# A change to a kernel

A Trainium2 kernel in raw Bass. Each change is traced through the code before it is run; then its result is given, and at the end why.

## The inputs

From the reference program:

~~~python
D_MODEL = 1024
BATCH = 1
SEQ = 2048
DEPTH = 1
DEC_BATCH = 8
DEC_SEQ = 8
PAST_LEN = 2048
PAGE_SIZE = 128
HEAD_DIM = 64
N_HEADS = D_MODEL // HEAD_DIM
N_HEADS_A = N_HEADS // 2
N_HEADS_B = N_HEADS - N_HEADS_A
D_A = N_HEADS_A * HEAD_DIM
D_B = N_HEADS_B * HEAD_DIM
N_IN = 3 * D_A + 3 * D_B + N_HEADS_A
_SPLITS = (D_A, 2 * D_A, 3 * D_A, 3 * D_A + D_B, 3 * D_A + 2 * D_B, 3 * D_A + 3 * D_B)
ROPE_DIM = HEAD_DIM // 4
ROPE_THETA = 500000.0
D_FF = 4 * D_MODEL
DILATED_PAIRS = ((128, 1), (512, 4), (2048, 16))
WIN_MAX = 2048
MAX_DIL = 16
Q_BLOCK = 128
RMS_EPS = 1e-6
NEG_INF = -1e30
FORGET_BIAS = 8.0
kernel_name = 'hybrid_fox_dilated_decoder_step'
_drawn_inputs = setup_inputs
def setup_inputs(seed: int = 0) -> dict:
    key = jax.random.key(seed)
    ks = jax.random.split(key, 20)
    n_pages = PAST_LEN // PAGE_SIZE
    n_used = DEC_BATCH * n_pages
    n_pool = n_used + n_used // 4
    wb = min(WIN_MAX, PAST_LEN)
    nrm = jax.random.normal
    f32 = jnp.float32
    return {
        'x_prompt': nrm(ks[0], (BATCH, SEQ, D_MODEL), f32),
        'x_sample': nrm(ks[1], (DEC_BATCH, DEC_SEQ, D_MODEL), f32),
        'cache_k': nrm(ks[2], (DEPTH, n_pool, PAGE_SIZE, N_HEADS_A, HEAD_DIM), f32),
        'cache_v': nrm(ks[3], (DEPTH, n_pool, PAGE_SIZE, N_HEADS_A, HEAD_DIM), f32),
        'cache_logf': jax.nn.log_sigmoid(FORGET_BIAS + 0.5 * nrm(ks[4], (DEPTH, n_pool, PAGE_SIZE, N_HEADS_A), f32)),
        'state_win_k': nrm(ks[5], (DEPTH, DEC_BATCH, wb, N_HEADS_B, HEAD_DIM), f32),
        'state_win_v': nrm(ks[6], (DEPTH, DEC_BATCH, wb, N_HEADS_B, HEAD_DIM), f32),
        'page_table': jax.random.permutation(ks[7], n_pool)[:n_used].reshape(DEC_BATCH, n_pages).astype(jnp.int32),
        'g_attn': 1.0 + 0.02 * nrm(ks[8], (DEPTH, D_MODEL), f32),
        'w_in': nrm(ks[9], (DEPTH, D_MODEL, N_IN), f32) * D_MODEL ** -0.5,
        'b_f': FORGET_BIAS + 0.1 * nrm(ks[10], (DEPTH, N_HEADS_A), f32),
        'g_qa': 1.0 + 0.02 * nrm(ks[11], (DEPTH, HEAD_DIM), f32),
        'g_ka': 1.0 + 0.02 * nrm(ks[12], (DEPTH, HEAD_DIM), f32),
        'g_qb': 1.0 + 0.02 * nrm(ks[13], (DEPTH, HEAD_DIM), f32),
        'g_kb': 1.0 + 0.02 * nrm(ks[14], (DEPTH, HEAD_DIM), f32),
        'w_o': nrm(ks[15], (DEPTH, D_MODEL, D_MODEL), f32) * D_MODEL ** -0.5,
        'g_mlp': 1.0 + 0.02 * nrm(ks[16], (DEPTH, D_MODEL), f32),
        'w_up': nrm(ks[17], (DEPTH, D_MODEL, D_FF), f32) * D_MODEL ** -0.5,
        'w_down': nrm(ks[18], (DEPTH, D_FF, D_MODEL), f32) * D_FF ** -0.5,
    }
def setup_inputs(seed=0):
    import zlib
    import numpy as np
    out = dict(_drawn_inputs(seed))
    spreads = {}
    factors = {'cache_logf': 8.0,
     'g_attn': 2.923,
     'g_qa': 8.0,
     'g_ka': 3.126,
     'g_qb': 8.0,
     'g_kb': 2.927,
     'g_mlp': 3.181}
    for name, (base, spread) in spreads.items():
        noise = np.random.default_rng([zlib.crc32(name.encode()), seed]).standard_normal(out[name].shape)
        drawn = base * np.exp(spread * noise) if base else spread * noise
        out[name] = __import__('jax').numpy.asarray(drawn.astype(out[name].dtype))
    for name, factor in factors.items():
        out[name] = (out[name] * factor).astype(out[name].dtype)
    return out
~~~

## The kernel

This version passes the check below. Parts that the changes do not touch are left out, as marked.

~~~python
import itertools
from contextlib import ExitStack
import numpy as np
import concourse.bass as bass
from concourse import mybir
F32 = mybir.dt.float32
F32R = mybir.dt.float32r
BF16 = mybir.dt.bfloat16
I32 = mybir.dt.int32
ALU = mybir.AluOpType
ACT = mybir.ActivationFunctionType
AX_X = mybir.AxisListType.X
ds = bass.ds
P = 128
D_MODEL = 1024
SEQ = 2048
DEC_BATCH = 8
DEC_SEQ = 8
# ... lines 19 to 24 left out
KC = D_MODEL // P
TILES = SEQ // P
N_TILES = TILES + 1
ROWS = N_TILES * P
N_SAMPLE = DEC_BATCH * DEC_SEQ
# ... lines 30 to 32 left out
FBLK = 256
class Phase:
# ... lines 35 to 46 left out
    def ps(self, name, shape, dt=F32):
        return self.ctx.enter_context(self.nc.psum_tensor(f"{self.name}_{name}", shape, dt))
# ... lines 49 to 55 left out
def load_constants(nc, c, dram):
    with Phase(nc, "const") as ph:
        loaded = ph.sem("loaded")
# ... lines 59 to 64 left out
        def _(sp):
            pairs = [(c["ident"][:, :], dram["ident"]), (c["mask"][:, :], dram["mask"]),
                     (c["upto"][:, :], dram["upto"])]
            for dst, src in pairs:
                sp.dma_start(dst, src).then_inc(loaded, 16)
            sp.wait_ge(loaded, 16 * len(pairs))
            sp.wait_ge(ones_set, 1)
PASS_COLS = 2 * D_G
W_COLS = PASS_COLS + N_FA
def project(nc, c, dram, fox_in):
    w_in = dram["w_in"]
# ... lines 76 to 81 left out
    with Phase(nc, "proj") as ph:
        w_in_slot = ph.sb("w_raw", [P, 2, W_COLS])
        w_hi = [[ph.sb(f"w_hi{k}", [P, W_COLS], F32R) for k in range(KC)],
                [fox_in["w"][:, k, :] for k in range(2)] + [ph.sb(f"w_hi1{k}", [P, W_COLS], F32R) for k in range(2, KC)]]
        w_lo = [[ph.sb(f"w_lo{j}{k}", [P, W_COLS], F32R) for k in range(KC)] for j in range(2)]
# ... lines 87 to 120 left out
        w_split = ph.sem("w_split")
# ... lines 122 to 127 left out
        hi_done = ph.sem("hi_done")
# ... lines 129 to 131 left out
        product = ph.sem("product")
# ... lines 133 to 167 left out
        def w_arrived(eng, p, k):
            if p == 0:
                eng.wait_ge(w_loaded[k % W_SLOTS], 16 * 2 * (k // W_SLOTS + 1))
            else:
                eng.wait_ge(w_loaded[0], 16 * (2 * -(-KC // W_SLOTS) + KC * (p - 1) + 1 + k))
# ... lines 173 to 175 left out
        def _(sp):
# ... lines 177 to 185 left out
            def keep_xt(i, j):
                n, slot, _use = at(0, i, j)
                sp.wait_ge(hi_done, n + 1)
# ... lines 189 to 192 left out
            def load_xt(p, i, j):
                n, slot, _use = at(p, i, j)
                sp.wait_ge(product, n + 1)
# ... lines 196 to 214 left out
            sp.sem_inc(x_turned, 2)
            sp.sem_inc(squared, 2)
            for slot in range(2):
                sp.sem_inc(z_sent[slot], 32)
                sp.sem_inc(zt_sent[slot], 32)
# ... lines 220 to 225 left out
            for k in range(4, KC):
                if k >= W_SLOTS:
                    sp.wait_ge(w_split, k - W_SLOTS + 1)
# ... lines 229 to 236 left out
            for i in range(0, PAIRS - 1):
# ... lines 238 to 241 left out
                sp.wait_ge(w_split, KC + i)
# ... lines 243 to 246 left out
            sp.wait_ge(w_split, KC + PAIRS - 1)
# ... lines 248 to 259 left out
            for p in (1, 2):
# ... lines 261 to 265 left out
                if p == 1:
                    sp.wait_ge(w_split, KC * 2)
# ... lines 268 to 271 left out
                for i in range(1, PAIRS - 1):
# ... lines 273 to 276 left out
                    if p == 1:
                        sp.wait_ge(w_split, KC * 2 + i)
# ... lines 279 to 282 left out
                if p == 1:
                    sp.wait_ge(w_split, KC * 2 + PAIRS - 1)
# ... lines 285 to 288 left out
                else:
                    for slot in range(2):
                        sp.wait_ge(zt_sent[slot], 32 + 32 * (TILES // 2))
# ... lines 292 to 302 left out
            for slot in range(2):
                sp.wait_ge(zt_sent[slot], 32 + 32 * TILES)
# ... lines 305 to 307 left out
        def _(act):
            def hi_w(p, k):
                w_arrived(act, p, k)
                act.activation(w_part(w_hi, p, k), w_raw[w_slot(p, k)][:, 0:width[p]],
                               ACT.Copy).then_inc(w_hi_done, 1)
            def hi_x(i, j):
# ... lines 314 to 319 left out
                act.wait_ge(product, n + 1)
                if use > 0:
                    act.wait_ge(xt_kept[slot], 32 * use)
                act.activation(x_hi[:, slot, :], xg[:, :], ACT.Copy).then_inc(hi_done, 1)
            def scale(p, i, j):
# ... lines 325 to 327 left out
                act.wait_ge(product, n + 3)
                act.wait_ge(z_sent[slot], 32 * (use + 1))
                by = rstd[:, ds(2 * i + j, 1)]
                if p == 0:
                    both = z_ps[slot][:, :].rearrange("p (b n) -> p b n", b=2)[:, :, 0:THIRD]
                    act.activation(z[:, slot, 0:2 * THIRD].rearrange("p (b n) -> p b n", b=2), both,
                                   ACT.Copy, scale=by).then_inc(z_out, 1)
                    act.wait_ge(fa_out, n + 3)
                    act.activation(z[:, slot, 2 * THIRD:PASS_COLS], t_ps[slot][:, 0:PASS_COLS - 2 * THIRD],
                                   ACT.Copy, scale=by).then_inc(z_out, 1)
                else:
                    for q in range(2):
                        act.activation(z[:, slot, q * D_G:(q + 1) * D_G], z_ps[slot][:, q * D_G:(q + 1) * D_G],
                                       ACT.Copy, scale=by).then_inc(z_out, 1)
# ... lines 342 to 347 left out
            def hi_zt(p, i, j):
# ... lines 349 to 351 left out
                act.activation(zt_hi[slot].bitcast(F32R), t_ps[slot][:, :], ACT.Copy).then_inc(zt_hi_done, 1)
            act.sem_inc(z_out, 4)
# ... lines 354 to 390 left out
        def _(pool):
            pool.sem_inc(lo_done, 1)
            pool.memset(minus_half[:, :], -0.5).then_inc(pool_set, 1)
            pool.wait_ge(pool_set, 1)
            def lo_x(i, j):
# ... lines 396 to 399 left out
                pool.wait_ge(hi_done, n + 1)
                pool.tensor_tensor(x_lo[:, slot, :], xg[:, :], x_hi[:, slot, :].bitcast(F32),
                                   ALU.subtract).then_inc(lo_done, 1)
# ... lines 403 to 446 left out
        def _(dve):
            def lo_w(p, k):
                dve.wait_ge(w_hi_done, KC * p + k + 1)
                dve.tensor_tensor(w_part(w_lo, p, k), w_raw[w_slot(p, k)][:, 0:width[p]],
                                  w_part(w_hi, p, k).bitcast(F32), ALU.subtract).then_inc(w_split, 1)
# ... lines 452 to 465 left out
            def forget(i, j):
                n, slot, _use = at(0, i, j)
                dve.wait_ge(rstd_done, n + 1)
                dve.wait_ge(product, n + 3)
# ... lines 470 to 485 left out
            def lo_zt(p, i, j):
                r, slot, _use = zt_at(p, i, j)
                dve.wait_ge(zt_hi_done, r + 1)
                dve.tensor_tensor(zt_lo[slot].bitcast(F32R), t_ps[slot][:, :], zt_hi[slot],
                                  ALU.subtract).then_inc(zt_lo_done, 1)
            dve.sem_inc(fa_out, 2)
            dve.sem_inc(hsum, 1)
            dve.sem_inc(zt_lo_done, 2)
# ... lines 494 to 560 left out
        def _(pe):
# ... lines 562 to 570 left out
            def products(p, i, j, first=False, between=None):
                n, slot, _use = at(p, i, j)
                if p == 0:
                    pe.wait_ge(hi_done, n + 1)
# ... lines 575 to 583 left out
                for k in range(KC):
# ... lines 585 to 587 left out
                    if first:
                        pe.wait_ge(w_split, KC * p + k + 1)
# ... lines 590 to 595 left out
                mm.then_inc(product, 1)
# ... lines 597 to 605 left out
            def sum_logf():
                pe.wait_ge(fa_out, 2 + N_TILES)
                pe.wait_ge(before_done, TILES)
# ... lines 609 to 614 left out
            pe.sem_inc(product, 2)
# ... lines 616 to 622 left out
            for p in (1, 2):
                pe.wait_ge(w_split, KC * (p + 1))
# ... lines 625 to 642 left out
LOW_BASE = [[k[0] for k in LOW_ORDER].index(m) for m in range(MACROS)] + [len(LOW_ORDER)]
# ... lines 644 to 675 left out
def load_fox_in(sp, dram, fox_in):
    for half in range(2):
        rows = slice(half * HD, (half + 1) * HD)
        sp.dma_start(fox_in["ka"][rows, :, :].bitcast(F32), turned_rows(dram, half, 0, True, 0, 0))\
            .then_inc(fox_in["loaded"], 16)
        sp.dma_start(fox_in["qa"][rows, :, :].bitcast(F32), turned_rows(dram, 0, 0, False, 0, 0))\
            .then_inc(fox_in["loaded"], 16)
    sp.dma_start(fox_in["decay"][:, :, :], dram["negc"][0:2, 0:Q_COLS].partition_broadcast(P))\
        .then_inc(fox_in["loaded"], 16)
FOX_IN = 5 * 16
def attend_fox(nc, c, dram, fox_in, dil_in, spare):
# ... lines 687 to 691 left out
    with Phase(nc, "fox") as ph:
# ... lines 693 to 733 left out
        added = ph.sem("added")
# ... lines 735 to 759 left out
        def ka_arrived(eng, p, x):
            n = MACROS * p + x
            if n == 0:
                eng.wait_ge(fox_in["loaded"], FOX_IN)
            else:
                eng.wait_ge(ka_loaded[n % KA_SLOTS], 32 * (n // KA_SLOTS + (n % KA_SLOTS > 0)))
        def queries_arrived(eng, p, m):
            if p == 0 and m == 0:
                eng.wait_ge(fox_in["loaded"], FOX_IN)
# ... lines 769 to 871 left out
        def _(pool):
# ... lines 873 to 881 left out
            for G in range(UNITS):
# ... lines 883 to 908 left out
                pool.sem_inc(added, 1)
        @block.scalar
        def _(act):
            def fetch_sums(n):
# ... lines 913 to 915 left out
                act.activation(den[:, n % 2, :], x_ps[0:HD + 1, :], ACT.Copy).then_inc(den_out, 1)
            def fetch_output(n):
# ... lines 918 to 920 left out
                act.activation(o_f[:, n % 2, :], o_ps[n % 2][:, :], ACT.Copy).then_inc(o_out, 1)
# ... lines 922 to 930 left out
            for G in range(UNITS + 6):
                if G < UNITS:
# ... lines 933 to 938 left out
                    if G >= 4:
                        act.wait_ge(pv, G - 3)
                        act.wait_ge(added, G - 3)
# ... lines 942 to 957 left out
        def _(dve):
            def largest(p, o):
# ... lines 960 to 963 left out
                if p == 0 and x == 0:
                    dve.wait_ge(fox_in["loaded"], FOX_IN)
# ... lines 966 to 1015 left out
        def _(pe):
# ... lines 1017 to 1085 left out
            def denominators(n):
                take_x()
                pe.wait_ge(added, last_unit(n) + 1)
# ... lines 1089 to 1148 left out
NS_DIL = len(DIL_STEPS)
FAR_END = [s for s, step in enumerate(DIL_STEPS) if step[0][0] == 16][-1] + 1
# ... lines 1151 to 1166 left out
def dilated_plan(pair):
    plan = [dict(low=[], turn=[]) for _ in range(NS_DIL)]
    for ahead in range(2):
        if pair + ahead == HEAD_PAIRS:
            continue
        if pair + ahead == 0:
            counts = [16] + [8] * 7
            first, done, turns = 0, LOW_BASE[1], [None, 0, 3, 7]
        else:
            counts = [80 * (k + 1) // 18 - 80 * k // 18 for k in range(18)]
            first, done, turns = -11, 0, [FAR_END - NS_DIL, FAR_END - NS_DIL + 1, 1, 6]
# ... lines 1178 to 1198 left out
def attend_dilated(nc, c, dram, dil_in, samp_in):
# ... lines 1200 to 1205 left out
    with Phase(nc, "dil") as ph:
# ... lines 1207 to 1241 left out
        added = ph.sem("added")
# ... lines 1243 to 1347 left out
        def _(pool):
# ... lines 1349 to 1360 left out
            for G in range(STEPS):
# ... lines 1362 to 1393 left out
                pool.sem_inc(added, 1)
        @block.scalar
        def _(act):
            def fetch_near(p, m):
# ... lines 1398 to 1400 left out
                act.activation(o_f[:, m * Q_COLS:(m + 1) * Q_COLS], o_ps[m % 2][:, :], ACT.Copy).then_inc(o_out, 1)
            def fetch_sums(n):
# ... lines 1403 to 1405 left out
                act.activation(den[:, n % 2, :], x_ps[0:HD + 1, :], ACT.Copy).then_inc(den_out, 1)
# ... lines 1407 to 1414 left out
            for G in range(STEPS + TAIL + 1):
                if G < STEPS:
# ... lines 1417 to 1422 left out
                    if G >= PT_N // 2:
                        act.wait_ge(pv, G - PT_N // 2 + 1)
                        act.wait_ge(added, G - PT_N // 2 + 1)
# ... lines 1426 to 1511 left out
        def _(pe):
# ... lines 1513 to 1586 left out
            def denominators(n):
                take_x()
                p, m = divmod(n, MACROS)
                pe.wait_ge(added, NS_DIL * p + (NS_DIL if m == MACROS - 1 else FAR_END))
# ... lines 1591 to 1654 left out
def turns_at(slot):
    first, rest = [], []
# ... lines 1657 to 1695 left out
def attend_samples(nc, c, dram, samp_in, spare, o_in, o_loaded):
    NUMBER, EMPTIED = turn_table()
    with Phase(nc, "samp") as ph:
# ... lines 1699 to 1728 left out
        after = ph.sb("after", [P, P])
# ... lines 1730 to 1849 left out
        def _(act):
# ... lines 1851 to 1862 left out
            def empty(x):
# ... lines 1864 to 1866 left out
                if what == "r":
                    act.wait_ge(turned, e + 1)
                    act.activation(r_hi[:, 4 * s2:4 * s2 + 4, :], src[:, :].rearrange("p (h m) -> p h m", m=P),
                                   ACT.Copy).then_inc(r_hi_done, 1)
# ... lines 1871 to 1873 left out
                if what == "k":
                    if G >= 2:
                        act.wait_ge(scored, G - 1)
                    act.activation(kT[:, s2, G % 2, :, t * P:(t + 1) * P],
                                   src[:, :].rearrange("p (j m) -> p j m", m=P), ACT.Copy).then_inc(emptied[0], 1)
                else:
# ... lines 1880 to 1882 left out
                    act.activation(pT[:, G % 2, 0:w], src[:, 0:w], ACT.Copy).then_inc(emptied[0], 1)
# ... lines 1884 to 1908 left out
            for slot in range(SLOTS):
# ... lines 1910 to 1918 left out
                if slot == LF_SLOT:
                    act.wait_ge(pick_loaded, 16)
                    act.activation(pick[:, :, :].rearrange("p i m -> p (i m)"), pick_in, ACT.Copy).then_inc(pick_set, 1)
# ... lines 1922 to 2069 left out
        def _(pe):
# ... lines 2071 to 2174 left out
            for k in range(2):
                for x in range(2):
                    for j in range(4):
                        mm = pe.transpose(t_ps[k][:, (4 * x + j) * N_SAMPLE:(4 * x + j + 1) * N_SAMPLE],
                                          staged[:, 2 * k + x, j * P:(j + 1) * P],
                                          c["ident"][0:N_SAMPLE, 0:N_SAMPLE])
# ... lines 2181 to 2183 left out
            for slot in range(SLOTS):
# ... lines 2185 to 2188 left out
                if 1 <= slot <= N_GROUPS:
                    scores(slot - 1)
                for x in b:
                    turn(x)
                if v is not None:
                    products(v, 0)
                for x in d:
# ... lines 2196 to 2201 stand in the diff
        o_hi = ph.sb("o_hi", [P, D_MODEL], F32R)
        o_lo = ph.sb("o_lo", [P, D_MODEL], F32R)
        h = ph.sb("h", [P, D_MODEL])
        hg = ph.sb("hg", [P, D_MODEL])
        w_raw = [(h, hg)[k // 2][:, k % 2 * D_G:(k % 2 + 1) * D_G] for k in range(4)]
        g_mlp = ph.sb("g_mlp", [P, KC])
        stat = ph.sb("stat", [P, 3])
        minus_half = ph.sb("minus_half", [P, 1])
        to_ps = ph.ps("to", [P, D_MODEL])
        th_ps = ph.ps("th", [P, D_MODEL])
        pr_ps = [ph.ps(f"pr{j}", [P, D_MODEL]) for j in range(2)]
        consts = ph.sem("consts")
        x_loaded = ph.sems("x_loaded")
        half_set = ph.sem("half_set")
        w_loaded = ph.sems("w_loaded", 4)
        w_hi_done = ph.sem("w_hi_done")
        w_split = ph.sem("w_split")
        o_turned = ph.sem("o_turned")
        o_hi_done = ph.sem("o_hi_done")
        o_lo_done = ph.sem("o_lo_done")
        product = ph.sem("product")
        added = ph.sem("added")
# ... lines 2224 to 2230 left out
        h_lo_done = ph.sem("h_lo_done")
        block = ph.block()
        rows_of = [min(P, SEQ + N_SAMPLE - (first + t) * P) for t in range(tiles)]
        @block.sync
        def _(sp):
            def load_o(t):
                if t >= 2:
                    sp.wait_ge(o_turned, t - 1)
                load_heads(sp, dram, o_in, o_loaded, rows_of[t], first, t)
# ... lines 2240 to 2243 left out
            if g == 1:
                sp.wait_ge(sent, 16 * GROUPS_T[0][1])
            for k in range(4):
                load_w(k)
            sp.dma_start(g_mlp[:, :], dram["g_mlp"]).then_inc(consts, 16)
            for k in range(4, 2 * KC):
                sp.wait_ge(w_split, k - 3)
                load_w(k)
# ... lines 2252 to 2258 stand in the diff
        def _(act):
            def hi_o(t):
                act.wait_ge(o_turned, t + 1)
                for q in range(2):
                    if t > 0:
                        act.wait_ge(product, 2 * t + q - 1)
                    half = slice(q * D_G, (q + 1) * D_G)
                    act.activation(o_hi[:, half], to_ps[:, half], ACT.Copy).then_inc(o_hi_done, 1)
            def hi_h(t):
                n = rows_of[t]
                act.wait_ge(hg_done, 2 * (t + 1))
                act.activation(h_hi[:, :, t * P:t * P + n], hg[:, :].rearrange("p (k m) -> p k m", m=P)[:, :, 0:n],
                               ACT.Copy).then_inc(h_hi_done, 1)
            for k in range(2 * KC):
                if k == 2:
                    hi_o(0)
                act.wait_ge(w_loaded[k % 4], 16 * (k // 4 + 1))
                act.activation(w_hi[:, k // 2, k % 2 * D_G:(k % 2 + 1) * D_G], w_raw[k % 4], ACT.Copy).then_inc(w_hi_done, 1)
# ... lines 2277 to 2282 stand in the diff
                act.activation(h[:, :], x1[:, t, :], ACT.Square, accum_out=stat[:, 0:1]).then_inc(squared, 1)
                act.wait_ge(rstd_done, t + 1)
# ... lines 2285 to 2294 stand in the diff
            def lo_h(t):
                n = rows_of[t]
                pool.wait_ge(h_hi_done, t + 1)
                pool.tensor_tensor(h_lo[:, :, t * P:t * P + n], hg[:, :].rearrange("p (k m) -> p k m", m=P)[:, :, 0:n],
                                   h_hi[:, :, t * P:t * P + n].bitcast(F32), ALU.subtract).then_inc(h_lo_done, 1)
            pool.memset(minus_half[:, :], -0.5).then_inc(half_set, 1)
            pool.wait_ge(half_set, 1)
# ... lines 2302 to 2307 left out
        def _(dve):
            def lo_o(t):
                for q in range(2):
                    dve.wait_ge(o_hi_done, 2 * t + q + 1)
                    half = slice(q * D_G, (q + 1) * D_G)
                    dve.tensor_tensor(o_lo[:, half], to_ps[:, half], o_hi[:, half].bitcast(F32), ALU.subtract)\
                        .then_inc(o_lo_done, 1)
            def gain(t):
                dve.wait_ge(h_turned, t + 1)
                if t > 0:
                    dve.wait_ge(h_lo_done, t)
# ... lines 2319 to 2323 left out
            for k in range(2 * KC):
                if k == 2:
                    lo_o(0)
                dve.wait_ge(w_hi_done, k + 1)
                half = slice(k % 2 * D_G, (k % 2 + 1) * D_G)
                dve.tensor_tensor(w_lo[:, k // 2, half], w_raw[k % 4], w_hi[:, k // 2, half].bitcast(F32),
                                  ALU.subtract).then_inc(w_split, 1)
            dve.wait_ge(consts, 16)
# ... lines 2332 to 2337 stand in the diff
                for q in range(2):
                    part = x1[:, t, q * D_G:(q + 1) * D_G]
                    dve.tensor_tensor(part, pr_ps[t % 2][:, q * D_G:(q + 1) * D_G], part, ALU.add).then_inc(added, 1)
                dve.wait_ge(squared, t + 1)
                dve.tensor_scalar(stat[:, 1:2], stat[:, 0:1], 1.0 / D_MODEL, EPS, ALU.mult, ALU.add)\
                    .then_inc(mean_done, 1)
                if t > 0:
                    gain(t - 1)
            for t in (tiles - 2, tiles - 1):
                if t == tiles - 1:
                    gain(t)
                n = rows_of[t]
# ... lines 2350 to 2360 stand in the diff
                pe.wait_ge(o_loaded[t % 2], 16 * (t // 2 + 1))
                if t > 0:
                    pe.wait_ge(o_lo_done, 2 * t)
                for k in range(KC):
                    mm = pe.transpose(to_ps[:, k * P:(k + 1) * P], o_in[:, t % 2, k * P:(k + 1) * P].bitcast(F32),
                                      c["ident"][:, :])
                mm.then_inc(o_turned, 1)
            def turn_h(t):
                pe.wait_ge(h_done, t + 1)
                if t > 0:
                    pe.wait_ge(hg_done, 2 * t)
# ... lines 2372 to 2377 stand in the diff
                    pe.wait_ge(o_lo_done, 2 * t + half + 1)
                    if half == 0 and t >= 2:
                        pe.wait_ge(added, 2 * (t - 1))
                    for k in range(half * KC // 2, (half + 1) * KC // 2):
                        if t == 0:
                            pe.wait_ge(w_split, 2 * (k + 1))
                        a = slice(k * P, (k + 1) * P)
                        for q in range(2):
                            b = slice(q * D_G, (q + 1) * D_G)
                            out = pr_ps[t % 2][:, b]
                            pe.matmul(out, o_hi[:, a], w_hi[:, k, b], start=(k == 0), stop=False)
                            pe.matmul(out, o_hi[:, a], w_lo[:, k, b], start=False, stop=False)
                            mm = pe.matmul(out, o_lo[:, a], w_hi[:, k, b], start=False, stop=(k == KC - 1))
                    mm.then_inc(product, 1)
                    if half == 0 and t + 1 < tiles:
# ... lines 2393 to 2404 stand in the diff
    PIECES = 4
    with Phase(nc, f"mlp{g}") as ph:
        w_raw, w_loaded, w_hi_done, w_split = w_in["raw"], w_in["loaded"], w_in["hi_done"], w_in["split"]
        w_hi, w_lo = [w_in[x][:, :, :].rearrange("p (b q) f -> p b q f", q=PIECES) for x in ("hi", "lo")]
        r = spare[:, :].rearrange("p (f t) -> p f t", f=FB)
        u = ph.sb("u", [P, FB, 512])
        if g == 0:
            u_hi = ph.sb("u_hi", [P, 2, FB, 512], F32R)
# ... lines 2413 to 2420 stand in the diff
        u_hi_done = ph.sem("u_hi_done")
        u_lo_done = ph.sem("u_lo_done")
        y_done = ph.sem("y_done")
        y_added = ph.sem("y_added")
        block = ph.block()
        def blocks(eng, body):
            with eng.Fori(0, BLOCKS // 2 - 1) as i:
                body(2 * i, 0, True)
# ... lines 2429 to 2431 left out
        def next_step(b, par, ch):
            if ch + 1 < NCH:
                return par, ch + 1, NCH * b + ch + 1
            return 1 - par, 0, NCH * b + ch + 1
        def u_slot(par, ch):
            return (NCH * par + ch) % 2
        @block.sync
        def _(sp):
            def load(b, q):
                if q < 2:
                    src = dram["w_up"][q * HALF * P:(q + 1) * HALF * P, ds(b * FBLK, FBLK)]\
                        .rearrange("(k p) f -> p k f", p=P)
                    dst = w_raw[:, q % 2, :].rearrange("p (k f) -> p k f", f=FBLK)
                else:
                    src = dram["w_down"][ds(b * FBLK + (q - 2) * P, P), :]
                    dst = w_raw[:, q % 2, :]
                sp.dma_start(dst, src).then_inc(w_loaded[q % 2], 16)
            for q in range(2, PIECES):
                sp.wait_ge(w_split, q - 1)
                load(0, q)
            if g == 0:
                for t in range(2):
                    load_heads(sp, dram, o_in, o_loaded, P, GROUPS_T[1][0], t)
            with sp.Fori(0, BLOCKS - 1) as i:
                for q in range(PIECES):
                    sp.wait_ge(w_split, PIECES * (i + 1) + q - 1)
                    load(i + 1, q)
            for t in range(tiles):
                sp.wait_ge(y_added, 2 * (tiles * (BLOCKS - 1) + t + 1))
                sp.dma_start(dram["y"][(first + t) * P:(first + t + 1) * P, :], x1[:, t, :]).then_inc(out_sent, 16)
            if g == 1:
                sp.wait_ge(out_sent, 16 * (GROUPS_T[0][1] + GROUPS_T[1][1]))
        @block.scalar
        def _(act):
            def hi_w(b, par):
                for q in range(2 if isinstance(b, int) and b == 0 else 0, PIECES):
                    act.wait_ge(w_loaded[q % 2], 16 * (2 * b + q // 2 + 1))
                    act.activation(w_hi[:, par, q, :], w_raw[:, q % 2, :], ACT.Copy).then_inc(w_hi_done, 1)
            def relu(s, par, ch):
                n = chunks[ch][3]
                act.wait_ge(up_done, s + 1)
                if not (isinstance(s, int) and s == 0):
                    act.wait_ge(sq_done, s)
                act.activation(r[:, :, 0:n], u_ps[u_slot(par, ch)][:, :, 0:n], ACT.Relu).then_inc(relu_done, 1)
# ... lines 2476 to 2478 left out
                act.activation(u_hi[:, u_slot(par, ch), :, 0:n], u[:, :, 0:n], ACT.Copy).then_inc(u_hi_done, 1)
            def body(b, par, more):
                for ch in range(NCH):
# ... lines 2482 to 2484 left out
                    if more or ch + 1 < NCH:
# ... lines 2486 to 2491 left out
            def tile_count(s, par, ch):
# ... lines 2493 to 2495 left out
                while k < 0:
                    k += NCH
                    nb = nb - 1
                return tiles * nb + sum(x[1] for x in chunks[:k + 1])
# ... lines 2500 to 2515 left out
        def _(pool):
            def square(s, ch):
                n = chunks[ch][3]
# ... lines 2519 to 2522 left out
            def body(b, par, more):
                for ch in range(NCH):
                    if more or ch + 1 < NCH:
# ... lines 2526 to 2530 left out
        def _(dve):
            def lo_w(b, par):
                for q in range(2 if isinstance(b, int) and b == 0 else 0, PIECES):
                    dve.wait_ge(w_hi_done, PIECES * b + q + 1)
                    dve.tensor_tensor(w_lo[:, par, q, :], w_raw[:, q % 2, :], w_hi[:, par, q, :].bitcast(F32),
                                      ALU.subtract).then_inc(w_split, 1)
            def lo_u(s, par, ch):
                n = chunks[ch][3]
                slot = u_slot(par, ch)
                dve.wait_ge(u_hi_done, s + 1)
                dve.tensor_tensor(u_lo[:, slot, :, 0:n], u[:, :, 0:n], u_hi[:, slot, :, 0:n].bitcast(F32),
                                  ALU.subtract).then_inc(u_lo_done, 1)
            def body(b, par, more):
                for ch, (t0, nt, _c0, n) in enumerate(chunks):
                    if ch == 0 and more:
                        lo_w(b + 1, 1 - par)
                    for m in range(nt):
                        if m == 2 and (more or ch + 1 < NCH):
# ... lines 2549 to 2553 left out
                        for q in range(2):
                            part = x1[0:rows, t, q * D_G:(q + 1) * D_G]
# ... lines 2556 to 2561 left out
        def _(pe):
            def up(s, par, ch):
                _t0, _nt, c0, n = chunks[ch]
                slot = u_slot(par, ch)
                if not (isinstance(s, int) and s < 2):
                    pe.wait_ge(relu_done, s - 1)
                for f in range(FB):
                    for k in range(KC):
                        a = slice((k % HALF) * FBLK + f * P, (k % HALF) * FBLK + (f + 1) * P)
                        out = u_ps[slot][:, f, 0:n]
                        hi, lo = w_hi[:, par, k // HALF, a], w_lo[:, par, k // HALF, a]
                        pe.matmul(out, hi, h_hi[:, k, c0:c0 + n], start=(k == 0), stop=False)
                        pe.matmul(out, hi, h_lo[:, k, c0:c0 + n], start=False, stop=False)
                        mm = pe.matmul(out, lo, h_hi[:, k, c0:c0 + n], start=False, stop=(k == KC - 1))
                mm.then_inc(up_done, 1)
            def down(b, par, ch, first_tiles):
                t0, nt, _c0, n = chunks[ch]
                slot = u_slot(par, ch)
                pe.wait_ge(u_lo_done, NCH * b + ch + 1)
                for m in range(nt):
# ... lines 2582 to 2586 left out
                    for q in range(2):
                        out = out_ps[0:rows, q * D_G:(q + 1) * D_G]
                        b_ = slice(q * D_G, (q + 1) * D_G)
                        for f in range(FB):
                            a = slice(m * P, m * P + rows)
                            hi, lo = u_hi[:, slot, f, a], u_lo[:, slot, f, a]
                            pe.matmul(out, hi, w_hi[:, par, 2 + f, b_], start=(f == 0), stop=False)
                            pe.matmul(out, hi, w_lo[:, par, 2 + f, b_], start=False, stop=False)
                            mm = pe.matmul(out, lo, w_hi[:, par, 2 + f, b_], start=False, stop=(f == FB - 1))
                    mm.then_inc(y_done, 1)
            def body(b, par, more):
                for ch in range(NCH):
                    if more or ch + 1 < NCH:
                        np_, nch, s = next_step(b, par, ch)
                        if nch == 0:
# ... lines 2602 to 2609 stand in the diff
            with pe.Fori(1, BLOCKS // 2 - 1) as i:
                body(2 * i, 0, True)
                body(2 * i + 1, 1, True)
            body(BLOCKS - 2, 0, True)
            body(BLOCKS - 1, 1, False)
def load_mlp_in(sp, dram, w_raw, w_loaded):
    for q in range(2):
        src = dram["w_up"][q * KC // 2 * P:(q + 1) * KC // 2 * P, 0:FBLK].rearrange("(k p) f -> p k f", p=P)
        sp.dma_start(w_raw[:, q, :].rearrange("p (k f) -> p k f", f=FBLK), src).then_inc(w_loaded[q], 16)
def load_heads(sp, dram, o_in, o_loaded, n, first, t):
    sp.dma_start(o_in[0:n, t % 2, 0:D_MODEL].bitcast(F32), dram["att"][(first + t) * P:(first + t) * P + n, :])\
        .then_inc(o_loaded[t % 2], 16)
GROUPS_T = ((0, TILES // 2), (TILES // 2, TILES // 2 + 1))
def finish(nc, c, dram, ph, o_in, o_loaded, spare):
    sent = ph.sem("out_sent")
    for g, (first, tiles) in enumerate(GROUPS_T):
        w_in = {"loaded": ph.sems(f"w_loaded{g}_"), "hi_done": ph.sem(f"w_hi_done{g}"), "split": ph.sem(f"w_split{g}")}
        with Phase(nc, f"fin{g}") as tile:
            tokens = min(tiles * P, TILES // 2 * P + N_SAMPLE)
            h_hi = tile.sb("h_hi", [P, KC, tokens], F32R)
            h_lo = tile.sb("h_lo", [P, KC, tokens], F32R)
            x1 = tile.sb("x1", [P, tiles, D_MODEL])
            w_in["raw"] = tile.sb("w_raw", [P, 2, D_MODEL])
            w_in["hi"] = tile.sb("w_hi", [P, KC, D_MODEL], F32R)
            w_in["lo"] = tile.sb("w_lo", [P, KC, D_MODEL], F32R)
            join_heads(nc, c, dram, g, first, tiles, h_hi, h_lo, x1, o_in, o_loaded[g], w_in, sent)
            mlp(nc, c, dram, g, first, tiles, h_hi, h_lo, x1, w_in, o_in, o_loaded[1], spare, sent)
def build(nc, dram):
    with Phase(nc, "all") as ph:
        c = {"ident": ph.sb("ident", [P, P]), "mask": ph.sb("mask", [P, 2 * P]),
             "upto": ph.sb("upto", [P, P]), "ones": ph.sb("ones", [P, P]),
             "logf": ph.sb("logf", [P, N_TILES * HEADS]), "before": ph.sb("before", [P, TILES * HEADS])}
        load_constants(nc, c, dram)
        with Phase(nc, "fox_in") as ahead:
            fox_in = {"w": ahead.sb("w", [P, 2, W_COLS], F32R), "squares": ahead.sb("squares", [P, D_MODEL]),
                      "loaded": ph.sem("fox_in_loaded")}
            for k, name in enumerate(("ka", "qa")):
                fox_in[name] = fox_in["w"][:, k, 0:D_MODEL].rearrange("p (z t) -> p z t", z=2)
            fox_in["decay"] = fox_in["squares"][:, :].rearrange("p (z t) -> p z t", z=2)
            project(nc, c, dram, fox_in)
            with Phase(nc, "samp_in") as ahead:
# ... lines 2651 to 2658 left out
                o_loaded = [ph.sems(f"o_loaded{g}_") for g in range(2)]
                attend_samples(nc, c, dram, samp_in, fox_in["squares"], fox_in["w"], o_loaded[0])
            finish(nc, c, dram, ph, fox_in["w"], o_loaded, fox_in["squares"])
def shape_constants():
# ... lines 2663 to 2668 left out
    pos = np.concatenate([np.arange(SEQ), PAST + np.tile(np.arange(DEC_SEQ), DEC_BATCH),
                          np.zeros(ROWS - SEQ - N_SAMPLE, int)]).astype(f)
# ... lines 2671 to 2684 left out
    pick = (np.arange(N_SAMPLE)[:, None] == row[None, :] // DEC_SEQ % HEADS
            + HEADS * (2 * np.arange(DEC_BATCH // 2)[:, None, None] + row[None, :] // (HEADS * DEC_SEQ))).astype(f)
    pick = pick.transpose(1, 0, 2).reshape(N_SAMPLE, -1)
# ... lines 2688 to 2701 left out
def layout(inputs):
    a = {k: np.asarray(v) for k, v in inputs.items()}
    out = {
        "x": np.concatenate([a["x_prompt"].reshape(SEQ, D_MODEL), a["x_sample"].reshape(N_SAMPLE, D_MODEL),
                             np.zeros((ROWS - SEQ - N_SAMPLE, D_MODEL), np.float32)]),
        "g_attn": a["g_attn"][0].reshape(KC, P).T,
        "g_mlp": a["g_mlp"][0].reshape(KC, P).T,
# ... lines 2709 to 2715 left out
    for name in ("w_in", "b_f", "g_qa", "g_ka", "g_qb", "g_kb", "w_o", "w_up", "w_down"):
# ... lines 2717 to 2719 left out
OUTS = {
    "y": (ROWS, D_MODEL),
# ... lines 2722 to 2732 left out
    dram = {n: nc.dram_tensor(f"in_{n}", v.shape, mybir.dt.from_np(v.dtype), kind="ExternalInput").ap()
            for n, v in arrays.items()}
    for n, shape in OUTS.items():
        dram[n] = nc.dram_tensor(f"out_{n}", shape, F32, kind="ExternalOutput").ap()
    for n, shape in SCRATCH.items():
        dram[n] = nc.dram_tensor(f"scratch_{n}", shape, F32).ap()
# ... lines 2739 to 2752 left out
~~~

## The check

Each version is built for the chip and then run in the instruction-level simulator with its race detector on. The run must end, and the outputs must be finite and agree with the reference within bounds. A version can fail by a data race, a semaphore race, a deadlock, NaN or inf, wrong values, a read of memory that it has not written, or a refusal by the build. The simulator fills memory that was never written with NaN and refuses most reads of bytes that still belong to an earlier tile.

## Change 1, to the kernel above

~~~diff
--- before.py
+++ after.py
@@ -2196,6 +2196,10 @@
                     turn(x)
                 if v is not None:
                     products(v, 1)
+def token_chunks(first, tiles):
+    tokens = min(tiles * P, (TILES - first) * P + N_SAMPLE)
+    per = -(-tiles // -(-tokens // 512))
+    return [(t, min(per, tiles - t), t * P, min(per * P, tokens - t * P)) for t in range(0, tiles, per)]
 def join_heads(nc, c, dram, g, first, tiles, h_hi, h_lo, x1, o_in, o_loaded, w_in, sent):
     with Phase(nc, f"join{g}") as ph:
         w_hi, w_lo = w_in["hi"], w_in["lo"]
@@ -2252,7 +2256,9 @@
             for n, (a, b) in enumerate(((0, 1), (1, tiles))):
                 sp.dma_start(x1[:, a:b, :], dram["x"][(first + a) * P:(first + b) * P, :]
                              .rearrange("(t p) n -> p t n", p=P)).then_inc(x_loaded[n], 16)
-            for t in range(2, tiles):
+                if n == 0:
+                    load_o(2)
+            for t in range(3, tiles):
                 load_o(t)
             load_mlp_in(sp, dram, w_in["raw"], w_in["loaded"])
         @block.scalar
@@ -2277,6 +2283,11 @@
             for t in range(tiles):
                 if t + 1 < tiles:
                     hi_o(t + 1)
+                else:
+                    act.wait_ge(product, 2 * tiles - 1)
+                    for q in range(2):
+                        act.wait_ge(w_in["loaded"][q], 16)
+                        act.activation(w_hi[:, q, :], w_in["raw"][:, q, :], ACT.Copy).then_inc(w_in["hi_done"], 1)
                 act.wait_ge(added, 2 * (t + 1))
                 if t > 0:
                     act.wait_ge(h_turned, t)
@@ -2285,10 +2296,6 @@
                 act.activation(h[:, :], x1[:, t, :], ACT.Copy, scale=stat[:, 2:3]).then_inc(h_done, 1)
                 if t > 0:
                     hi_h(t - 1)
-            act.wait_ge(product, 2 * tiles)
-            for q in range(2):
-                act.wait_ge(w_in["loaded"][q], 16)
-                act.activation(w_hi[:, q, :], w_in["raw"][:, q, :], ACT.Copy).then_inc(w_in["hi_done"], 1)
             hi_h(tiles - 1)
         @block.gpsimd
         def _(pool):
@@ -2332,6 +2339,11 @@
             for t in range(tiles):
                 if t + 1 < tiles:
                     lo_o(t + 1)
+                else:
+                    for q in range(2):
+                        dve.wait_ge(w_in["hi_done"], q + 1)
+                        dve.tensor_tensor(w_lo[:, q, :], w_in["raw"][:, q, :], w_hi[:, q, :].bitcast(F32),
+                                          ALU.subtract).then_inc(w_in["split"], 1)
                 dve.wait_ge(product, 2 * (t + 1))
                 if t < 2:
                     dve.wait_ge(x_loaded[t], 16)
@@ -2350,11 +2362,6 @@
                 dve.wait_ge(h_hi_done, t + 1)
                 dve.tensor_tensor(h_lo[:, :, t * P:t * P + n], hg[:, :].rearrange("p (k m) -> p k m", m=P)[:, :, 0:n],
                                   h_hi[:, :, t * P:t * P + n].bitcast(F32), ALU.subtract).then_inc(h_lo_done, 1)
-                if t == tiles - 2:
-                    for q in range(2):
-                        dve.wait_ge(w_in["hi_done"], q + 1)
-                        dve.tensor_tensor(w_lo[:, q, :], w_in["raw"][:, q, :], w_hi[:, q, :].bitcast(F32),
-                                          ALU.subtract).then_inc(w_in["split"], 1)
         @block.tensor
         def _(pe):
             def turn_o(t):
@@ -2372,6 +2379,18 @@
                 for k in range(KC):
                     mm = pe.transpose(th_ps[:, k * P:(k + 1) * P], h[:, k * P:(k + 1) * P], c["ident"][:, :])
                 mm.then_inc(h_turned, 1)
+            def up_first(f):
+                _t0, per, _c0, n = token_chunks(first, tiles)[0]
+                pe.wait_ge(w_in["split"], 2)
+                pe.wait_ge(h_lo_done, per)
+                pe.wait_ge(added, 2 * (tiles - 1))
+                out = pr_ps[tiles % 2][:, f * 512:f * 512 + n]
+                for k in range(KC):
+                    a = k % (KC // 2) * FBLK + f * P
+                    hi, lo = w_hi[:, k // (KC // 2), a:a + P], w_lo[:, k // (KC // 2), a:a + P]
+                    pe.matmul(out, hi, h_hi[:, k, 0:n], start=(k == 0), stop=False)
+                    pe.matmul(out, hi, h_lo[:, k, 0:n], start=False, stop=False)
+                    pe.matmul(out, lo, h_hi[:, k, 0:n], start=False, stop=(k == KC - 1))
             turn_o(0)
             for t in range(tiles):
                 for half in range(2):
@@ -2393,12 +2412,12 @@
                         turn_o(t + 1)
                 if t > 0:
                     turn_h(t - 1)
+            up_first(0)
             turn_h(tiles - 1)
+            up_first(1)
 def mlp(nc, c, dram, g, first, tiles, h_hi, h_lo, x1, w_in, o_in, o_loaded, spare, out_sent):
-    tokens = min(tiles * P, (TILES - first) * P + N_SAMPLE)
-    NCH = -(-tokens // 512)
-    per = -(-tiles // NCH)
-    chunks = [(t, min(per, tiles - t), t * P, min(per * P, tokens - t * P)) for t in range(0, tiles, per)]
+    chunks = token_chunks(first, tiles)
+    NCH = len(chunks)
     FB = FBLK // P
     BLOCKS = D_FF // FBLK
     HALF = KC // 2
@@ -2413,8 +2432,9 @@
         else:
             u_hi = o_in[:, :, 0:D_MODEL].rearrange("p s (f t) -> p s f t", f=FB)
         u_lo = ph.sb("u_lo", [P, 2, FB, 512], F32R)
-        u_ps = [ph.ps(f"u{j}", [P, FB, 512]) for j in range(2)]
         y_ps = [ph.ps(f"y{j}", [P, D_MODEL]) for j in range(2)]
+        u_at = {j: ph.ps(f"u{j}", [P, FB, 512]) for j in ((0, 1) if tiles % 2 == 0 else (1, 0))}
+        u_ps = [u_at[0], u_at[1]]
         up_done = ph.sem("up_done")
         relu_done = ph.sem("relu_done")
         sq_done = ph.sem("sq_done")
@@ -2602,8 +2622,7 @@
                             pe.wait_ge(w_split, PIECES * (b + 2))
                         up(s, np_, nch)
                     down(b, par, ch, isinstance(b, int) and b == 0)
-            pe.wait_ge(w_split, PIECES // 2)
-            up(0, 0, 0)
+            pe.sem_inc(up_done, 1)
             pe.wait_ge(w_split, PIECES)
             body(0, 0, True)
             body(1, 1, True)
~~~

### Trace

1. The diff, hunk by hunk.
 - `token_chunks` is lifted out of `mlp`.
 - Join sync queue: `load_o(2)` moves between the two `x1` loads. It touches `o_in`, `o_turned`, `x_loaded`.
 - Join scalar: the copies of `w_in["raw"]` into `w_hi[:, q, :]` move into the last trip, with the wait lowered to `product` 2*tiles-1.
 - Join vector: the `w_lo[:, q, :]` subtractions move into the last trip, incrementing `w_in["split"]`.
 - Join tensor: `up_first(f)` writes `pr_ps[tiles % 2]`, with calls around `turn_h(tiles - 1)`.
 - `mlp`: chunks come from the helper, `y_ps` is allocated before `u`, and the order of `u` depends on parity.
 - `mlp` tensor: `up(0, 0, 0)` and its `w_split` wait give way to `pe.sem_inc(up_done, 1)`.

2. Chunk values. For g=0, tokens are min(1024, 2112) = 1024, `per` is 4, and the chunks are (0,4,0,512) and (4,4,512,512). For g=1, tokens are min(1152, 1024+64) = 1088, ceil(1088/512) = 3, `per` is 3, and the widths are 384, 384, 320. `len(chunks)` is 2 and 3, the old `NCH` values, so the helper changes no number.

3. Does `load_o(2)` block the second `x1` load for ever? It waits for `o_turned` 1, which comes from `turn_o(0)`. That turn needs `o_loaded[0]` and the identity, and no second-half `x1`. Vector first needs `x_loaded[1]` at t=1, after `turn_o(0)`. Remaining loads start at 3, so tiles 2 to tiles-1 are each loaded once. Closed by `for t in range(3, tiles)`.

4. Does the earlier copy into `w_hi[:, 0:2, :]` overwrite w_o blocks still in use? Each tile raises `product` twice. For tiles=8, 15 is half 0 of tile 7; for tiles=9, 17 is half 0 of tile 8. Half 0 reads k 0 to 3 and half 1 reads k 4 to 7. The copy writes blocks 0 and 1 only. The Trainium skill (TensorE) states that matmuls start and complete in program order, so the increment on the last matmul of half 0 covers every earlier read of blocks 0 and 1. `w_lo` blocks 0 and 1 are written after `hi_done`, which follows the same wait. `w_in["raw"]` is separate from the `h`/`hg` staging, and `act.wait_ge(w_in["loaded"][q], 16)` covers its DMA.

5. Is there a cycle at the last trip? Take tiles=8. Scalar at t=7 waits for `product` 15. The tensor queue reaches half 0 of tile 7 after `turn_h(5)`, which needs `h_done` 6 (scalar t=5) and `hg_done` 10 (`gain(4)`, vector t=5). Half 0 needs `o_lo_done` 15 from `lo_o(7)` in vector trip 6, and `added` 12 from trips 0 to 5. None depends on scalar or vector trip 7.
 Scalar then supplies `hi_done` and vector supplies `split` 2. Vector waits for `product` 16, which needs only `o_lo_done` 16, also from trip 6. `turn_h(6)` needs `h_done` 7 and `hg_done` 12, both from trip 6.

6. Can `up_first(0)` block `turn_h(7)` while its own waits need that turn? It needs `split` 2 (vector before its `product` wait), `h_lo_done` 4, and `added` 14 (through trip 6). `h_lo_done` 4 needs `h_hi_done` 4, and `hi_h(3)` runs in scalar trip 4. The pool's loop over `lo_h` is left out, but `gain(6)` already needs `h_lo_done` 6. `gain(6)` also waits for `h_turned` 7, supplied before `up_first(0)`. For tiles=9 the numbers are `h_lo_done` 3 and `added` 16, with the same order. No cycle appears.

7. Is the PSUM target free inside join? `pr_ps[tiles % 2]` was last used by tile tiles-2, which has the same parity. For tiles=8 that is tile 6 in `pr_ps[0]`; for tiles=9, tile 7 in `pr_ps[1]`. `added` 2*(tiles-1) counts both reads of that tile. Vector's last read concerns tile tiles-1 in the other pair of banks. `th_ps` is another pair. f=0 and f=1 each start a group in their own 2 KiB bank, so neither start clears the other's bits. No bank conflict.

8. Are the operands the ones that `up(0,0,0)` used? With q=4, `w_hi[:, 0, k // HALF, a]` is flat block k//4, and the slice starts at (k%4)*256 + f*128, as in `up_first`. The moving operand is columns 0:n, with n 512 or 384. The three products and their start/stop flags match. The arithmetic is the old one, with F32R operands into fp32 PSUM.

9. Physical placement in `mlp`. Each tensor is 4 KiB per partition, two banks. If allocation goes in order, join gives `to` 0-1, `th` 2-3, `pr0` 4-5, `pr1` 6-7. `mlp` gives `y0` 0-1, `y1` 2-3, then for tiles=8 `u0` 4-5 = `pr0`, and for tiles=9 `u1` 4-5, `u0` 6-7 = `pr1`. The addresses coincide with the product's home in both groups, so the numbers would physically be under `u_ps[0]`. The allocator itself is not printed.

10. Is the hand-over ordered? The last matmul of `up_first(1)` carries no increment, and `pe.sem_inc(up_done, 1)` is a sequencer instruction. The Trainium skill (PSUM) warns that such an increment is no completion signal. Ordering therefore rests on the end of join's block, whose code is left out. The final `h_lo` subtraction by vector similarly reaches `mlp` with no printed wait on its last `h_lo_done`, which points to a boundary that waits for completion. This point stays unproved but is not the strongest concern. `up_done` values remain 1 for s=0 and 2 for s=1, so `relu` counts agree.

11. Who writes the bytes that `relu(0)` reads, and under which name? The read is `u_ps[u_slot(par, ch)][:, :, 0:n]`, with slot 0. `u_ps[0]` is created by `ph.ps(f"u{j}", ...)` in the `mlp` phase, after `with Phase(nc, f"join{g}")` has closed and released `pr`. The writers were matmuls into `pr_ps[tiles % 2]`. With `up(0, 0, 0)` removed, no instruction in `mlp` writes `u0` before that read: the next `up` is s=1, into slot 1. On silicon the data would persist. The check, however, refuses most reads of bytes that still belong to an earlier tile, and these bytes were last written for `pr`. Everything else that crosses from join to `mlp` (`h_hi`, `h_lo`, `x1`, `raw`, `hi`, `lo`) is allocated in the enclosing `fin` phase and keeps its name. This is the only crossing by address coincidence.

12. Rest of `mlp`. The removed wait for `w_split` 2 is covered by `up_first`'s wait on the same semaphore, and `pe.wait_ge(w_split, PIECES)` still guards `down`. The sync queue's wait for `w_split` 1 before reloading raw slot 0 is met by the earlier split. No SBUF is added, and PSUM remains eight banks.

13. Weighing. Counts, orders and values close. The block boundary in step 10 is a possible race only if it does not drain. The fault met first is the read in step 11: on every schedule, g=0's first `relu` reads `u0` bytes that only the released `pr0` wrote. The forecast is a refused read at that activation, with a pass remaining possible if ownership is not followed through raw PSUM allocations.

Verdict before the run: it reads memory that it has not written, or goes out of bounds (chance of passing: 35 in 100).

### Result

The version read memory that it had not written, or went out of bounds.

~~~text
RuntimeError: Attempt to read data for psum tensor mlp0_u0 (id: 32) accessed memory that's potentially conflicting with
  - join0_pr0 (line 48, 
~~~

## Why change 1 failed

Another version passed the same check. Against the failing version:

~~~diff
--- before.py
+++ after.py
@@ -2200,7 +2200,7 @@
     tokens = min(tiles * P, (TILES - first) * P + N_SAMPLE)
     per = -(-tiles // -(-tokens // 512))
     return [(t, min(per, tiles - t), t * P, min(per * P, tokens - t * P)) for t in range(0, tiles, per)]
-def join_heads(nc, c, dram, g, first, tiles, h_hi, h_lo, x1, o_in, o_loaded, w_in, sent):
+def join_heads(nc, c, dram, g, first, tiles, h_hi, h_lo, x1, o_in, o_loaded, w_in, u_first, sent):
     with Phase(nc, f"join{g}") as ph:
         w_hi, w_lo = w_in["hi"], w_in["lo"]
         o_hi = ph.sb("o_hi", [P, D_MODEL], F32R)
@@ -2213,7 +2213,9 @@
         minus_half = ph.sb("minus_half", [P, 1])
         to_ps = ph.ps("to", [P, D_MODEL])
         th_ps = ph.ps("th", [P, D_MODEL])
-        pr_ps = [ph.ps(f"pr{j}", [P, D_MODEL]) for j in range(2)]
+        pr_ps = [u_first[:, :, :].rearrange("p f t -> p (f t)"), ph.ps("pr", [P, D_MODEL])]
+        if tiles % 2:
+            pr_ps.reverse()
         consts = ph.sem("consts")
         x_loaded = ph.sems("x_loaded")
         half_set = ph.sem("half_set")
@@ -2415,7 +2417,7 @@
             up_first(0)
             turn_h(tiles - 1)
             up_first(1)
-def mlp(nc, c, dram, g, first, tiles, h_hi, h_lo, x1, w_in, o_in, o_loaded, spare, out_sent):
+def mlp(nc, c, dram, g, first, tiles, h_hi, h_lo, x1, w_in, u_first, o_in, o_loaded, spare, out_sent):
     chunks = token_chunks(first, tiles)
     NCH = len(chunks)
     FB = FBLK // P
@@ -2432,9 +2434,8 @@
         else:
             u_hi = o_in[:, :, 0:D_MODEL].rearrange("p s (f t) -> p s f t", f=FB)
         u_lo = ph.sb("u_lo", [P, 2, FB, 512], F32R)
+        u_ps = [u_first, ph.ps("u_more", [P, FB, 512])]
         y_ps = [ph.ps(f"y{j}", [P, D_MODEL]) for j in range(2)]
-        u_at = {j: ph.ps(f"u{j}", [P, FB, 512]) for j in ((0, 1) if tiles % 2 == 0 else (1, 0))}
-        u_ps = [u_at[0], u_at[1]]
         up_done = ph.sem("up_done")
         relu_done = ph.sem("relu_done")
         sq_done = ph.sem("sq_done")
@@ -2647,12 +2648,13 @@
             tokens = min(tiles * P, TILES // 2 * P + N_SAMPLE)
             h_hi = tile.sb("h_hi", [P, KC, tokens], F32R)
             h_lo = tile.sb("h_lo", [P, KC, tokens], F32R)
+            u_first = tile.ps("u_first", [P, FBLK // P, 512])
             x1 = tile.sb("x1", [P, tiles, D_MODEL])
             w_in["raw"] = tile.sb("w_raw", [P, 2, D_MODEL])
             w_in["hi"] = tile.sb("w_hi", [P, KC, D_MODEL], F32R)
             w_in["lo"] = tile.sb("w_lo", [P, KC, D_MODEL], F32R)
-            join_heads(nc, c, dram, g, first, tiles, h_hi, h_lo, x1, o_in, o_loaded[g], w_in, sent)
-            mlp(nc, c, dram, g, first, tiles, h_hi, h_lo, x1, w_in, o_in, o_loaded[1], spare, sent)
+            join_heads(nc, c, dram, g, first, tiles, h_hi, h_lo, x1, o_in, o_loaded[g], w_in, u_first, sent)
+            mlp(nc, c, dram, g, first, tiles, h_hi, h_lo, x1, w_in, u_first, o_in, o_loaded[1], spare, sent)
 def build(nc, dram):
     with Phase(nc, "all") as ph:
         c = {"ident": ph.sb("ident", [P, P]), "mask": ph.sb("mask", [P, 2 * P]),
~~~

The message names `mlp0_u0` and `join0_pr0`. With `tiles` = 8, `up_first` writes `out = pr_ps[tiles % 2][:, f * 512:f * 512 + n]`, which is `pr_ps[0]`. The join phase then closes. `mlp` allocates `u{j}` anew, and `pe.sem_inc(up_done, 1)` replaces `up(0, 0, 0)`. The scalar `relu` for step 0 waits for `up_done` 1 and reads `u_ps[0]`. The next `up` is step 1, into slot 1, so nothing wrote these bytes as `mlp0_u0`. The reading instruction is likely this `relu`, since the message is cut off.

The deciding rule is the stated check, confirmed by the message: most reads of bytes that still belong to an earlier tile are refused, and this one was.

The repair allocates `u_first` in the `fin` phase and passes it to both functions. `pr_ps` starts with it, `if tiles % 2: pr_ps.reverse()` keeps it at index `tiles % 2`, and `u_ps = [u_first, ...]` reads it. This cures the reliance on matching addresses, as producer and consumer share one allocation.

On a chip the bytes would likely persist where the placements coincide: the Trainium skill (PSUM) says nothing resets data within a process. The message shows the overlap for group 0; exact placement and group 1 were not run. So only the checker objects, provided the unprinted phase boundary orders the last matmul before the read.

The trace in hindsight. The cause was reached in step 11: "no instruction in `mlp` writes `u0` before that read". Recounted, the numbers of steps 2, 4 and 6 hold: chunks of 512, 512 and of 384, 384, 320; `product` 15 and 17; `added` 14 and 16.

The result settles the doubt whether ownership is followed through raw PSUM allocations, and it supports step 9's overlap for `pr0` and `u0`. Step 9's bank numbers rest on an unprinted allocator. Step 10 rests on the left-out phase end, and step 6 partly on the pool's left-out loop. The passing version keeps step 10's bare `pe.sem_inc(up_done, 1)`; its pass suggests that the simulator sees an ordering there and settles nothing about the chip.

To carry over. When a change moves a product's computation into an earlier phase, check that the buffer the later phase reads is the same allocation the product was written to. A new tensor landing on the same PSUM banks does not inherit the data in this checker.
